# Moving one in six weight low-part splits of the expert layer from the vector engine to GpSimd, with a second completion semaphore and new wait counts

A Trainium2 kernel in raw Bass, reviewed for correctness before it was run.

## The reference

~~~python
import math
import jax, jax.numpy as jnp
from jax import lax
import numpy as np
D_MODEL = 1024
BATCH = 1
SEQ = 256
DEPTH = 2
D_MIX = D_MODEL
HG_HEADS = 4
HG_WIDTH = D_MIX // 4
HG_HEAD_DIM = HG_WIDTH // HG_HEADS
HG_KEY_DIM = 64
HG_CHUNK = 16
LRU_WIDTH = D_MIX // 4
LRU_BLOCKS = 4
LRU_BLOCK_DIM = LRU_WIDTH // LRU_BLOCKS
CONV_WIDTH = 4
LRU_C = 8.0
DA_WIDTH = D_MIX - HG_WIDTH - LRU_WIDTH
DA_HEADS = 4
DA_HEAD_DIM = DA_WIDTH // (2 * DA_HEADS)
Q_BLOCK = 128
D_FF = 3584
N_EXPERTS = 8
TOP_K = 2
N_DENSE = (DEPTH + 1) // 2
N_MOE = DEPTH // 2
DN_ALPHA = (2.0 * DEPTH) ** 0.25
DN_BETA = (8.0 * DEPTH) ** -0.25
EPS = 1e-5
PROJ_SIZES = (HG_HEADS * HG_KEY_DIM, HG_HEADS * HG_KEY_DIM, HG_WIDTH, HG_WIDTH,
              LRU_WIDTH, LRU_WIDTH, DA_WIDTH, DA_WIDTH, DA_WIDTH)
PROJ_SPLITS = tuple(sum(PROJ_SIZES[:i + 1]) for i in range(len(PROJ_SIZES) - 1))
D_PROJ = sum(PROJ_SIZES)
kernel_name = 'hybrid_hgrn2_rglru_diffattn_moe_deepnorm'
def _layer_norm(x, g, b):
    xf = x.astype(jnp.float32)
    mu = jnp.mean(xf, axis=-1, keepdims=True)
    var = jnp.mean(jnp.square(xf - mu), axis=-1, keepdims=True)
    y = (xf - mu) * lax.rsqrt(var + EPS) * g.astype(jnp.float32) + b.astype(jnp.float32)
    return y.astype(x.dtype)
def _rms_heads(x, g, n_heads):
    B, S, W = x.shape
    xf = x.astype(jnp.float32).reshape(B, S, n_heads, W // n_heads)
    xf = xf * lax.rsqrt(jnp.mean(jnp.square(xf), axis=-1, keepdims=True) + EPS)
    return xf.reshape(B, S, W) * g.astype(jnp.float32)
def _hgrn2(q_raw, f_raw, i_raw, g_raw, lb, norm_g):
    B, S, _ = q_raw.shape
    H, DK, DV, C = HG_HEADS, HG_KEY_DIM, HG_HEAD_DIM, HG_CHUNK
    N = S // C
    z = f_raw.astype(jnp.float32)
    lbv = lb.astype(jnp.float32)
    logf = jnp.log(lbv + (1.0 - lbv) * jax.nn.sigmoid(z))
    k = (1.0 - lbv) * jax.nn.sigmoid(-z)
    q = jax.nn.silu(q_raw.astype(jnp.float32))
    v = i_raw.astype(jnp.float32)
    def to_chunks(t, d):
        return t.reshape(B, N, C, H, d).transpose(0, 3, 1, 2, 4)
    q, logf, k, v = to_chunks(q, DK), to_chunks(logf, DK), to_chunks(k, DK), to_chunks(v, DV)
    b = jnp.cumsum(logf, axis=3)
    causal = jnp.tril(jnp.ones((C, C), dtype=bool))[:, :, None]
    rel = b[:, :, :, :, None, :] - b[:, :, :, None, :, :]
    decay = jnp.exp(jnp.where(causal, rel, -jnp.inf))
    scores = jnp.einsum('bhntk,bhnsk,bhntsk->bhnts', q, k, decay)
    o_intra = jnp.einsum('bhnts,bhnsv->bhntv', scores, v)
    b_last = b[:, :, :, -1:, :]
    u = jnp.einsum('bhnsk,bhnsv->bhnkv', k * jnp.exp(b_last - b), v)
    chunk_decay = jnp.exp(b_last[:, :, :, 0, :])
    def step(state, inp):
        d_n, u_n = inp
        return d_n[..., None] * state + u_n, state
    _, s_in = lax.scan(step, jnp.zeros((B, H, DK, DV), jnp.float32),
                       (jnp.moveaxis(chunk_decay, 2, 0), jnp.moveaxis(u, 2, 0)))
    s_in = jnp.moveaxis(s_in, 0, 2)
    o_inter = jnp.einsum('bhntk,bhnkv->bhntv', q * jnp.exp(b), s_in)
    o = (o_intra + o_inter).transpose(0, 2, 3, 1, 4).reshape(B, S, H * DV)
    return _rms_heads(o, norm_g, H) * jax.nn.silu(g_raw.astype(jnp.float32))
def _linear_combine(c1, c2):
    a1, b1 = c1
    a2, b2 = c2
    return a1 * a2, a2 * b1 + b2
def _rglru_block(x_raw, gate_raw, conv_w, conv_b, wa, ba, wx, bx, lam):
    B, S, W = x_raw.shape
    xc = lax.conv_general_dilated(x_raw, conv_w[:, None, :], window_strides=(1,),
                                  padding=[(CONV_WIDTH - 1, 0)],
                                  dimension_numbers=('NWC', 'WIO', 'NWC'),
                                  feature_group_count=W) + conv_b
    xb = xc.reshape(B, S, LRU_BLOCKS, LRU_BLOCK_DIM)
    r = jax.nn.sigmoid((jnp.einsum('bsgi,gij->bsgj', xb, wa).reshape(B, S, W) + ba).astype(jnp.float32))
    i = jax.nn.sigmoid((jnp.einsum('bsgi,gij->bsgj', xb, wx).reshape(B, S, W) + bx).astype(jnp.float32))
    log_a = LRU_C * r * jax.nn.log_sigmoid(lam.astype(jnp.float32))
    a = jnp.exp(log_a)
    u = jnp.sqrt(-jnp.expm1(2.0 * log_a)) * i * xc.astype(jnp.float32)
    _, h = lax.associative_scan(_linear_combine, (a, u), axis=1)
    return h * jax.nn.gelu(gate_raw.astype(jnp.float32))
def _diff_attention(q_raw, k_raw, v_raw, lq1, lk1, lq2, lk2, norm_g, layer):
    B, S, _ = q_raw.shape
    H, d = DA_HEADS, DA_HEAD_DIM
    lam_init = 0.8 - 0.6 * math.exp(-0.3 * layer)
    lam = (jnp.exp(jnp.sum(lq1.astype(jnp.float32) * lk1.astype(jnp.float32)))
           - jnp.exp(jnp.sum(lq2.astype(jnp.float32) * lk2.astype(jnp.float32))) + lam_init)
    q = q_raw.reshape(B, S, H, 2, d).transpose(0, 2, 3, 1, 4)
    k = k_raw.reshape(B, S, H, 2, d).transpose(0, 2, 3, 1, 4)
    v = v_raw.reshape(B, S, H, 2 * d).transpose(0, 2, 1, 3)
    scale = d ** -0.5
    outs = []
    for blk in range(S // Q_BLOCK):
        s0 = blk * Q_BLOCK
        s1 = s0 + Q_BLOCK
        sc = jnp.einsum('bhcqd,bhckd->bhcqk', q[:, :, :, s0:s1], k[:, :, :, :s1]).astype(jnp.float32) * scale
        mask = jnp.arange(s1)[None, :] <= (s0 + jnp.arange(Q_BLOCK))[:, None]
        p = jax.nn.softmax(jnp.where(mask, sc, -jnp.inf), axis=-1)
        w = p[:, :, 0] - lam * p[:, :, 1]
        outs.append(jnp.einsum('bhqk,bhkv->bhqv', w.astype(v.dtype), v[:, :, :s1]))
    o = jnp.concatenate(outs, axis=2).transpose(0, 2, 1, 3).reshape(B, S, H * 2 * d)
    return _rms_heads(o, norm_g, H) * (1.0 - lam_init)
def _mixer(x, w_in, w_out, lb, hg_norm_g, conv_w, conv_b, wa, ba, wx, bx, lru_lambda,
           lq1, lk1, lq2, lk2, da_norm_g, layer):
    proj = x @ w_in
    hq, hf, hi, hg, lx, lg, dq, dk, dv = jnp.split(proj, PROJ_SPLITS, axis=-1)
    o_hg = _hgrn2(hq, hf, hi, hg, lb, hg_norm_g)
    o_lru = _rglru_block(lx, lg, conv_w, conv_b, wa, ba, wx, bx, lru_lambda)
    o_da = _diff_attention(dq, dk, dv, lq1, lk1, lq2, lk2, da_norm_g, layer)
    o = jnp.concatenate([o_hg, o_lru, o_da], axis=-1).astype(x.dtype)
    return o @ w_out
def _swiglu(x, wg, wu, wd):
    return (jax.nn.silu(x @ wg) * (x @ wu)) @ wd
def _moe(x, router_w, wg, wu, wd):
    B, S, D = x.shape
    xf = x.reshape(B * S, D)
    logits = (xf @ router_w).astype(jnp.float32)
    top_v, top_i = lax.top_k(logits, TOP_K)
    gates = jax.nn.softmax(top_v, axis=-1)
    combine = jnp.sum(jax.nn.one_hot(top_i, N_EXPERTS, dtype=jnp.float32) * gates[..., None], axis=1)
    y = jnp.zeros_like(xf)
    for e in range(N_EXPERTS):
        y = y + combine[:, e:e + 1].astype(x.dtype) * _swiglu(xf, wg[e], wu[e], wd[e])
    return y.reshape(B, S, D)
def setup_inputs(seed: int = 0) -> dict:
    key = jax.random.key(seed)
    ks = jax.random.split(key, 28)
    def nrm(k, shape, scale):
        return jax.random.normal(k, shape, jnp.float32) * scale
    u = jax.random.uniform(ks[11], (DEPTH, LRU_WIDTH), jnp.float32, 0.9, 0.999)
    s = u ** (1.0 / LRU_C)
    return {
        'x': nrm(ks[0], (BATCH, SEQ, D_MODEL), 1.0),
        'w_in': nrm(ks[1], (DEPTH, D_MODEL, D_PROJ), D_MODEL ** -0.5),
        'w_out': nrm(ks[2], (DEPTH, D_MIX, D_MODEL), DN_BETA * D_MIX ** -0.5),
        'hg_lb_logits': nrm(ks[3], (DEPTH, HG_HEADS * HG_KEY_DIM), 0.5),
        'hg_norm_g': 1.0 + nrm(ks[4], (DEPTH, HG_WIDTH), 0.02),
        'lru_conv_w': nrm(ks[5], (DEPTH, CONV_WIDTH, LRU_WIDTH), CONV_WIDTH ** -0.5),
        'lru_conv_b': nrm(ks[6], (DEPTH, LRU_WIDTH), 0.01),
        'lru_wa': nrm(ks[7], (DEPTH, LRU_BLOCKS, LRU_BLOCK_DIM, LRU_BLOCK_DIM), LRU_BLOCK_DIM ** -0.5),
        'lru_ba': nrm(ks[8], (DEPTH, LRU_WIDTH), 0.01),
        'lru_wx': nrm(ks[9], (DEPTH, LRU_BLOCKS, LRU_BLOCK_DIM, LRU_BLOCK_DIM), LRU_BLOCK_DIM ** -0.5),
        'lru_bx': nrm(ks[10], (DEPTH, LRU_WIDTH), 0.01),
        'lru_lambda': jnp.log(s) - jnp.log1p(-s),
        'da_lq1': nrm(ks[12], (DEPTH, DA_HEAD_DIM), 0.1),
        'da_lk1': nrm(ks[13], (DEPTH, DA_HEAD_DIM), 0.1),
        'da_lq2': nrm(ks[14], (DEPTH, DA_HEAD_DIM), 0.1),
        'da_lk2': nrm(ks[15], (DEPTH, DA_HEAD_DIM), 0.1),
        'da_norm_g': 1.0 + nrm(ks[16], (DEPTH, DA_WIDTH), 0.02),
        'ln1_g': 1.0 + nrm(ks[17], (DEPTH, D_MODEL), 0.02),
        'ln1_b': nrm(ks[18], (DEPTH, D_MODEL), 0.02),
        'ln2_g': 1.0 + nrm(ks[19], (DEPTH, D_MODEL), 0.02),
        'ln2_b': nrm(ks[20], (DEPTH, D_MODEL), 0.02),
        'ffn_wg': nrm(ks[21], (N_DENSE, D_MODEL, D_FF), D_MODEL ** -0.5),
        'ffn_wu': nrm(ks[22], (N_DENSE, D_MODEL, D_FF), D_MODEL ** -0.5),
        'ffn_wd': nrm(ks[23], (N_DENSE, D_FF, D_MODEL), DN_BETA * D_FF ** -0.5),
        'router_w': nrm(ks[24], (N_MOE, D_MODEL, N_EXPERTS), D_MODEL ** -0.5),
        'moe_wg': nrm(ks[25], (N_MOE, N_EXPERTS, D_MODEL, D_FF), D_MODEL ** -0.5),
        'moe_wu': nrm(ks[26], (N_MOE, N_EXPERTS, D_MODEL, D_FF), D_MODEL ** -0.5),
        'moe_wd': nrm(ks[27], (N_MOE, N_EXPERTS, D_FF, D_MODEL), DN_BETA * D_FF ** -0.5),
    }
def reference(x, w_in, w_out, hg_lb_logits, hg_norm_g, lru_conv_w, lru_conv_b, lru_wa, lru_ba,
              lru_wx, lru_bx, lru_lambda, da_lq1, da_lk1, da_lq2, da_lk2, da_norm_g,
              ln1_g, ln1_b, ln2_g, ln2_b, ffn_wg, ffn_wu, ffn_wd, router_w, moe_wg, moe_wu, moe_wd):
    lb_p = jax.nn.softmax(hg_lb_logits.astype(jnp.float32), axis=0)
    lb_all = jnp.cumsum(lb_p, axis=0) - lb_p[0:1]
    for l in range(DEPTH):
        h = _mixer(x, w_in[l], w_out[l], lb_all[l], hg_norm_g[l], lru_conv_w[l], lru_conv_b[l],
                   lru_wa[l], lru_ba[l], lru_wx[l], lru_bx[l], lru_lambda[l],
                   da_lq1[l], da_lk1[l], da_lq2[l], da_lk2[l], da_norm_g[l], l)
        x = _layer_norm(DN_ALPHA * x + h, ln1_g[l], ln1_b[l])
        j = l // 2
        if l % 2 == 0:
            f = _swiglu(x, ffn_wg[j], ffn_wu[j], ffn_wd[j])
        else:
            f = _moe(x, router_w[j], moe_wg[j], moe_wu[j], moe_wd[j])
        x = _layer_norm(DN_ALPHA * x + f, ln2_g[l], ln2_b[l])
    return x
_drawn_inputs = setup_inputs
def setup_inputs(seed=0):
    import zlib
    import numpy as np
    out = dict(_drawn_inputs(seed))
    spreads = {}
    factors = {'hg_lb_logits': 3.98,
     'hg_norm_g': 22.731,
     'lru_conv_b': 6.298,
     'lru_ba': 200.0,
     'lru_bx': 176.546,
     'da_norm_g': 6.408}
    for name, (base, spread) in spreads.items():
        noise = np.random.default_rng([zlib.crc32(name.encode()), seed]).standard_normal(out[name].shape)
        drawn = base * np.exp(spread * noise) if base else spread * noise
        out[name] = __import__('jax').numpy.asarray(drawn.astype(out[name].dtype))
    for name, factor in factors.items():
        out[name] = (out[name] * factor).astype(out[name].dtype)
    return out
~~~

## The kernel before

This version passed the check below.

Parts that the change does not touch are left out, as marked.

~~~python
import math
from contextlib import ExitStack
import concourse.bass as bass
from concourse import mybir
P = 128
SLOT_RAW = 6
SLOT_SPLIT = 3
PIECE = 2048
FAR = -3.0e38
def decoder_trunk(nc, x, w_in, w_out, hg_lb_logits, hg_norm_g, lru_conv_w, lru_conv_b, lru_wa, lru_ba,
                  lru_wx, lru_bx, lru_lambda, da_lq1, da_lk1, da_lq2, da_lk2, da_norm_g,
                  ln1_g, ln1_b, ln2_g, ln2_b, ffn_wg, ffn_wu, ffn_wd, router_w, moe_wg, moe_wu, moe_wd, out):
    f32, f32r, bf16 = mybir.dt.float32, mybir.dt.float32r, mybir.dt.bfloat16
    i8, i32, u32 = mybir.dt.int8, mybir.dt.int32, mybir.dt.uint32
    ALU, ACT, AX = mybir.AluOpType, mybir.ActivationFunctionType, mybir.AxisListType.X
    _, SEQ, D = x.shape
    DEPTH = w_in.shape[0]
    TB = SEQ // P
    DC = D // P
    NCOL = w_in.shape[2] // 256
    F = ffn_wg.shape[2]
    FB = F // 512
    E = moe_wg.shape[1]
    TOP_K = 2
    HALF = P // 2
    HEAVY, OVER = 4, 4
    LIGHT = E - HEAVY
    FULL = HEAVY + OVER
    COLS = FULL + LIGHT
    ALPHA = (2.0 * DEPTH) ** 0.25
    EPS = 1e-5
    DA_HEADS, DA_DIM, HG_DIM = 4, 64, 64
    HG_LEVELS = 9
    assert (SEQ, D, DEPTH, NCOL, FB * 512, E) == (256, 1024, 2, 12, F, 8)
    HQ, HF, HI, HG, LX, LG, DQ, DK, DV = 0, 1, 2, 3, 4, 5, 6, 8, 10
    ORDER = [HQ, HF, LX, LG, HI, DQ, DQ + 1, DK, DK + 1, HG, DV, DV + 1]
    TOKEN_MAJOR = (HI, HG, DV, DV + 1)
    OUT_ORDER = [1, 0, 2, 3]
    N_MIX = NCOL + len(OUT_ORDER)
    N_FFN = 6 * FB
# ... lines 41 to 46 left out
    C_LB, C_HGN, C_CW, C_CB, C_BA, C_BX, C_LAM, C_DAN, N_VEC = 0, 4, 8, 24, 28, 32, 36, 40, 48
    ctx = ExitStack()
    with ctx:
        def sb(name, shape, dt=f32, where=ctx):
            return where.enter_context(nc.sbuf_tensor(name, shape, dt))
        def sem(name):
            return ctx.enter_context(nc.semaphore(name))
# ... lines 54 to 147 left out
        best_f = sb("best_f", [P, TB, 8])
        hot = sb("hot", [P, TOP_K, TB, E])
        gates = sb("gates", [P, 4, TB])
        routed = sb("routed", [P, TB, E], bf16)
        combine = sb("combine", [P, TB, E])
        place = sb("place", [P, TB, E])
        size_key = sb("size_key", [P, E])
        above = sb("above", [P, E, E])
        order = sb("order", [P, E])
        cap = sb("cap", [P, E])
        over = sb("over", [P, 2, E])
        at_col = sb("at_col", [P, 2, E])
        sel = sb("sel", [P, 3, COLS, E])
        sel_off = sb("sel_off", [P, COLS, E])
        off = sb("off", [P, COLS])
        sel_tmp = sb("sel_tmp", [P, 2, TB, COLS, E])
        slot_gate = sb("slot_gate", [P, TB, COLS])
        slot_at = sb("slot_at", [P, TB, COLS])
        item_f = sb("item_f", [P, 1 + COLS])
        item_i = sb("item_i", [P, 1 + COLS], i32)
        gate_sb = sb("gate_sb", [P, 512])
        pick = sb("pick", [P, TB, P], f32r)
        pickT = sb("pickT", [P, SEQ], f32r)
        gate_tok = sb("gate_tok", [P, TB])
        gate_slot = sb("gate_slot", [P, 1])
        bank = [ctx.enter_context(nc.psum_tensor(f"bank{k}", [P, 512], f32)) for k in range(8)]
        full = [sem(f"full{k}") for k in range(SLOT_RAW)]
        hi_ready, lo_ready, used = sem("hi_ready"), sem("lo_ready"), sem("used")
        x_in = [sem(f"x_in{t}") for t in range(TB)]
        vec_in, gate_in, lam_in, norm_in, rw_in, stored = [
            sem(n) for n in "vec_in gate_in lam_in norm_in rw_in stored".split()]
        consts, consts2, lam_taken, vecT_done, vec_done, lam_exp, lam_done, lamB_done, lx_blank = [
            sem(n) for n in "consts consts2 lam_taken vecT_done vec_done lam_exp lam_done lamB_done lx_blank".split()]
        early_done, x_ready, xT_done, xT_hi_ready, xT_lo_ready, norm_used = [
            sem(n) for n in "early_done x_ready xT_done xT_hi_ready xT_lo_ready norm_used".split()]
        taken, f_ready, logf_done, qk_ready, rel_done, exp_done, side_done, level_done, level_taken = [
            sem(n) for n in ("taken f_ready logf_done qk_ready rel_done exp_done side_done "
                             "level_done level_taken").split()]
        xc_ready, gates_done, act_lru, tanh_done, root_in, root_done, gelu_in, gelu_sig, lru_out, lru_hi = [
            sem(n) for n in ("xc_ready gates_done act_lru tanh_done root_in root_done gelu_in gelu_sig "
                             "lru_out lru_hi").split()]
        score_done, score_taken, max_done, prob_done, ratio_done, w_done, wT_done, wT_taken = [
            sem(n) for n in "score_done score_taken max_done prob_done ratio_done w_done wT_done wT_taken".split()]
        hpv_done, hsq_done, hms_done, hstd_done, hgate_done, hout_done, hT_done, hT_hi_ready, mix_lo = [
            sem(n) for n in "hpv_done hsq_done hms_done hstd_done hgate_done hout_done hT_done hT_hi_ready mix_lo".split()]
        dpv_done, dsq_done, dms_done, dstd_done, dout_done, dT_done, dT_hi_ready = [
            sem(n) for n in "dpv_done dsq_done dms_done dstd_done dout_done dT_done dT_hi_ready".split()]
        soft_ready, decay_done, var_done, ln_std = [sem(n) for n in "soft_ready decay_done var_done ln_std".split()]
        d_silu, d_h, d_hi, d_lo, dense_early = [sem(n) for n in "d_silu d_h d_hi d_lo dense_early".split()]
        rw_hi_done, rw_split, logitT_done, logitT_taken, logit_done, gap_done, gap_exp = [
            sem(n) for n in "rw_hi_done rw_split logitT_done logitT_taken logit_done gap_done gap_exp".split()]
        routed_done, rank_done, items_done, xs_hi_done, xs_done = [
            sem(n) for n in "routed_done rank_done items_done xs_hi_done xs_done".split()]
        m_pick, m_pickT, m_slot, m_gath, m_xg_tok, m_xgT, m_xg_hi, m_xg_lo, m_back, m_acc = [
            sem(n) for n in "m_pick m_pickT m_slot m_gath m_xg_tok m_xgT m_xg_hi m_xg_lo m_back m_acc".split()]
        m_silu, m_h, m_T, m_T_hi, m_T_lo, m_y_hi, m_y_lo, m_gate, m_fold = [
            sem(n) for n in "m_silu m_h m_T m_T_hi m_T_lo m_y_hi m_y_lo m_gate m_fold".split()]
        dve_step, act_step, pool_step = sem("dve_step"), sem("act_step"), sem("pool_step")
        def ring(c, turns=0):
            return c % SLOT_RAW, c % SLOT_SPLIT, 16 * (c // SLOT_RAW + 1) + 16 * turns, c + SLOT_RAW * turns
        actT = [t[:, :].rearrange("p (c t) -> p c t", c=DC) for t in (actT_hi, actT_lo)]
        xg = [t[:, 0:DC * P].rearrange("p (c t) -> p c t", c=DC) for t in (actT_hi, actT_lo)]
        hT = [t[:, 0:4 * P].rearrange("p (c t) -> p c t", c=4) for t in (mixT_hi, mixT_lo)]
        x_half = [xg[0][:, :, 0:HALF], xg[0][:, :, HALF:P]]
        h_half = [hT[0][:, :, 0:HALF], hT[0][:, :, HALF:P]]
        def half_rows(b):
            return b[:, 0:4 * HALF].rearrange("p (c t) -> p c t", c=4)
        def half_cols(b):
            return b[:, :].rearrange("p (c t) -> p c t", c=4)[:, :, 0:HALF]
        mixT = [t[:, :].rearrange("p (c t) -> p c t", c=DC) for t in (mixT_hi, mixT_lo)]
        def xT_part(k, q):
            return actT[k][:, 4 * (q % 2):4 * (q % 2) + 4, q // 2 * P:(q // 2 + 1) * P]
        def round_heads(r):
            return (1, (2 * r, 2 * r + 1)) if r < 2 else (0, tuple(range(DA_HEADS)))
        in_v = w_in.rearrange("l (c p) (b n) -> l b p c n", p=P, n=256)
        out_v = w_out.rearrange("l (q c p) n -> l q p c n", p=P, c=2)
        up_v = [w[0].rearrange("(c p) (b n) -> b p c n", p=P, n=256) for w in (ffn_wg, ffn_wu)]
        down_v = ffn_wd[0].rearrange("(q c p) n -> q p c n", p=P, c=2)
        moe_up_v = [w[0].rearrange("e (c p) (b n) -> e b p c n", p=P, n=512) for w in (moe_wg, moe_wu)]
        moe_down_v = moe_wd[0].rearrange("e (q c p) n -> (e q) p c n", p=P, c=2)
        block = ctx.enter_context(nc.Block())
        @block.sync
        def _(sp):
            def load(c, src, turns=0, reuse=True):
                slot, _, _, n = ring(c, turns)
                if reuse:
                    sp.wait_ge(lo_ready, n - SLOT_RAW + 1)
                dst = raw[slot][:, :].rearrange("p (c n) -> p c n", c=src.shape[1])
                sp.dma_start(dst, src).then_inc(full[slot], 16)
            def load_vectors():
                rows = [(hg_lb_logits, C_LB, 4), (hg_norm_g, C_HGN, 4), (lru_conv_b, C_CB, 4), (lru_ba, C_BA, 4),
                        (lru_bx, C_BX, 4), (lru_lambda, C_LAM, 4), (da_norm_g, C_DAN, 8)]
                for v, at, n in rows:
                    sp.dma_start(vec_rows[at:at + n, :], v.rearrange("l (c p) -> (l c) p", p=P)).then_inc(vec_in, 16)
                sp.dma_start(vec_rows[C_CW:C_CW + 16, :],
                             lru_conv_w.rearrange("l j (c p) -> (l j c) p", p=P)).then_inc(vec_in, 16)
                for k, v in enumerate((da_lq1, da_lk1, da_lq2, da_lk2)):
                    sp.dma_start(lam_rows[:, k, :], v.rearrange("(a l) d -> a (l d)", a=1)).then_inc(lam_in, 16)
            def load_router():
                sp.dma_start(rw[:, :, :], router_w[0].rearrange("(c p) e -> p c e", p=P)).then_inc(rw_in, 16)
            def load_mixer(l):
                for j in range(NCOL):
                    load(MIX0[l] + j, in_v[l, ORDER[j]], reuse=MIX0[l] + j >= SLOT_RAW)
                    if l == 0 and j == 0:
                        for t in range(TB):
                            sp.dma_start(xres[:, t, :], x[0, t * P:(t + 1) * P, :]).then_inc(x_in[t], 16)
                    if l == 0 and j == 2:
                        load_vectors()
                for j, q in enumerate(OUT_ORDER):
                    load(MIX0[l] + NCOL + j, out_v[l, q])
            def load_up(c, m, e, b, turns):
                for h in range(2):
                    load(c + h, moe_up_v[m][e, b, :, 4 * h:4 * h + 4, :], turns)
            def load_down(c, e, b, turns):
                for h in range(2):
                    load(c + h, moe_down_v[2 * FB * e + 2 * b + h], turns)
            def load_blocks(e, i, last):
                load_up(ITEM0, 1, e, 1, FB * i)
                load_down(ITEM0 + 2, e, 0, FB * i)
                with sp.Fori(2, FB) as fb:
                    turns = FB * i + fb - 2
                    load_up(ITEM0 + 4, 0, e, fb, turns)
# ... lines 270 to 278 left out
            load_mixer(0)
            with sp.Fori(0, FB) as fb:
                for h in range(2):
                    for m in range(2):
# ... lines 283 to 286 left out
            load_mixer(1)
            load_up(MOE0, 0, 0, 0, 0)
            load_up(MOE0 + 2, 1, 0, 0, 0)
            load_up(MOE0 + 4, 0, 0, 1, 0)
            load_blocks(0, 0, False)
            sp.wait_ge(items_done, 1)
            last_full = sp.value_load(item_i[0:1, 0:1], min_val=HEAVY - 1, max_val=FULL - 1)
            with sp.Fori(0, last_full) as i:
                e = sp.value_load(item_i[0:1, bass.ds(i + 1, 1)], min_val=0, max_val=E - 1)
                e_next = sp.value_load(item_i[0:1, bass.ds(i + 2, 1)], min_val=0, max_val=E - 1)
                load_seam(e, e_next, i)
                load_blocks(e_next, i + 1, False)
            e = sp.value_load(item_i[0:1, bass.ds(last_full + 1, 1)], min_val=0, max_val=E - 1)
            e_next = sp.value_load(item_i[0:1, 1 + FULL:2 + FULL], min_val=0, max_val=E - 1)
            load_seam(e, e_next, last_full)
            load_blocks(e_next, last_full + 1, False)
# ... lines 303 to 311 left out
            for q in range(2 * TB):
                sp.wait_ge(x_ready, 2 * TB * (2 * DEPTH - 1) + q + 1)
                cols = slice(q % 2 * 512, (q % 2 + 1) * 512)
                sp.dma_start(out[0, q // 2 * P:(q // 2 + 1) * P, cols], xres[:, q // 2, cols]).then_inc(stored, 16)
            sp.wait_ge(stored, 16 * 2 * TB)
        @block.gpsimd
        def _(pool):
# ... lines 319 to 364 left out
                    part = fold[HALF * r:HALF * r + HALF, HALF * c:HALF * c + HALF]
                    step(pool.tensor_copy(part, ident[HALF * r:HALF * r + HALF, HALF * r:HALF * r + HALF]))
                step(pool.iota(iota_half[:, :], pattern=[[0, 2], [1, HALF]], base=0, channel_multiplier=0,
                               allow_small_or_imprecise_dtypes=True))
                step(pool.iota(tie[:, :], pattern=[[-1, E]], base=E - 1, channel_multiplier=0,
                               allow_small_or_imprecise_dtypes=True))
                step(pool.memset(tie[:, 0:1], 64.0 * SEQ))
                step(pool.memset(before[:, :], 1.0))
                select(before[:, :], [[1, P]], ALU.is_gt, 0, -1)
                pool.iota(iota_row[:, :], pattern=[[1, P]], base=0, channel_multiplier=0,
                          allow_small_or_imprecise_dtypes=True).then_inc(consts2, 1)
                pool.wait_ge(soft_ready, 1)
                step(pool.tensor_tensor(soft[:, 0, :], soft[:, 0, :], soft[:, 1, :], ALU.mult))
                step(pool.tensor_tensor(soft[:, 1, :], soft[:, 0, :], soft[:, 0, :], ALU.mult))
                step(pool.tensor_scalar(soft[:, 2, :], soft[:, 1, :], 1.0 / 19, 1.0 / 17, ALU.mult, ALU.add))
                for k in range(15, 0, -2):
                    step(pool.tensor_tensor(soft[:, 2, :], soft[:, 2, :], soft[:, 1, :], ALU.mult))
                    step(pool.tensor_scalar(soft[:, 2, :], soft[:, 2, :], 1.0 / k, None, ALU.add))
                step(pool.tensor_tensor(soft[:, 2, :], soft[:, 2, :], soft[:, 0, :], ALU.mult))
                step(pool.tensor_scalar(soft[:, 2, :], soft[:, 2, :], -2.0, None, ALU.mult))
                step(pool.tensor_tensor(decay[:, :], soft[:, 2, :], soft[:, 3, :], ALU.add))
                for l in range(DEPTH):
                    lam_init = 0.8 - 0.6 * math.exp(-0.3 * l)
                    step(pool.tensor_scalar(da_g[:, 4 * l:4 * l + 4], vec[:, C_DAN + 4 * l:C_DAN + 4 * l + 4],
                                            1.0 - lam_init, None, ALU.mult))
                step(pool.tensor_scalar(decay_neg[:, :], decay[:, :], -8.0, None, ALU.mult))
                pool.tensor_scalar(decay[:, :], decay[:, :], 8.0, None, ALU.mult).then_inc(decay_done, 1)
        @block.tensor
        def _(pe):
            def product(o, a, b, first, last):
                pe.matmul(o, a[0], b[0], start=first, stop=False, skip_group_check=True)
                pe.matmul(o, a[1], b[0], start=False, stop=False, skip_group_check=True)
                return pe.matmul(o, a[0], b[1], start=False, stop=last, skip_group_check=True)
            def piece(c, width, turns=0):
                _, k, _, n = ring(c, turns)
                pe.wait_ge(lo_ready, n + 1)
                return [t[:, :].rearrange("p (c n) -> p c n", n=width) for t in (w_hi[k], w_lo[k])]
            def keep_clock(k, times, width=512):
                for _ in range(times):
                    pe.matmul(bank[k][:, 0:width], zeros[:, :], keep[0][:, 0:width] if width > P else zeros[:, :],
                              start=True, stop=True)
            def transpose_x(n):
                for q in range(2 * TB):
                    t, h = q // 2, q % 2
                    if n == 0:
                        pe.wait_ge(x_in[t], 16)
                        pe.wait_ge(consts, 1)
                    else:
                        pe.wait_ge(x_ready, 2 * TB * (n - 1) + q + 1)
                    for c in range(4):
                        last = pe.transpose(bank[q][:, c * P:(c + 1) * P],
                                            xres[:, t, (4 * h + c) * P:(4 * h + c + 1) * P], ident[:, :])
                    last.then_inc(xT_done, 1)
                pe.wait_ge(xT_lo_ready, 2 * TB * (n + 1))
            def project(l, j):
                w = piece(MIX0[l] + j, 256)
                if j >= 4:
                    pe.wait_ge(taken, NCOL * l + j - 3)
                for g in range(2):
                    for c in range(DC):
                        if ORDER[j] in TOKEN_MAJOR:
                            a = [t[:, c, g * P:(g + 1) * P] for t in actT]
                            b = [t[:, c, :] for t in w]
                        else:
                            a = [t[:, c, g * P:(g + 1) * P] for t in w]
                            b = [t[:, c, :] for t in actT]
                        last = product(bank[j % 4][:, g * 256:(g + 1) * 256], a, b, c == 0, c == DC - 1)
                last.then_inc(used, 1)
            def level(l, m):
                if m == 0:
                    pe.wait_ge(qk_ready, l + 1)
                    a, b = hk[:, :], hq[:, :]
                else:
                    pe.wait_ge(side_done, 8 * l + m)
                    a = b = side[m % 2]
                    pe.wait_ge(level_taken, HG_LEVELS * l + m)
                w = 1 << max(m - 1, 0)
                for h in range(2):
                    r = slice(64 * h, 64 * h + 64)
                    for c in range(2):
# ... lines 445 to 448 left out
                        for t in range(TB):
                            q = 2 * t + c
                            s = slice(c * SEQ + t * P, c * SEQ + (t + 1) * P)
                            if m == 0:
                                last = pe.matmul(bank[4 + h][:, q * P:(q + 1) * P], a[r, s], b[r, s],
                                                 start=True, stop=True)
                            else:
                                odd = b[r, s].rearrange("p (n two w) -> p n two w", two=2, w=w)[:, :, 1, :]
                                o = bank[4 + h][:, q * 64:(q + 1) * 64].rearrange("p (n w) -> p n w", w=w)
# ... lines 458 to 491 left out
            def out_project(l, j, between=None):
                w = piece(MIX0[l] + NCOL + j, D)
                for c in range(2):
                    for t in range(TB):
                        last = out_part(w, j, c, t)
                    if c == 0 and between is not None:
                        between(l)
                last.then_inc(used, 1)
            def out_project_attention(l):
                for t in range(TB):
                    for j in (2, 3):
# ... lines 503 to 507 left out
                        if t == 1:
                            last.then_inc(used, 1)
                    if t == 0:
                        last.then_inc(early_done, 1)
# ... lines 512 to 528 left out
            for l in range(DEPTH):
# ... lines 530 to 593 left out
                with pe.Fori(0, FB) as fb:
                    for k in range(4):
                        w = piece(DENSE0 + k, 256, fb)
                        for g in range(2):
                            for c in range(DC):
                                last = product(bank[k][:, g * SEQ:(g + 1) * SEQ],
                                               [t[:, c, g * P:(g + 1) * P] for t in w],
                                               [t[:, c, :] for t in actT], c == 0, c == DC - 1)
                        last.then_inc(used, 1)
                    for h in range(2):
                        w = piece(DENSE0 + 4 + h, D, fb)
                        pe.wait_ge(d_lo, 2 * fb + h + 1)
                        for t in range(TB):
# ... lines 607 to 611 left out
                            if t == 0:
                                last.then_inc(dense_early, 1)
                        last.then_inc(used, 1)
            pe.wait_ge(rw_split, 1)
            for c in range(DC):
# ... lines 617 to 632 left out
            def up(c, m, turns, full, new=None):
                for h in range(2):
# ... lines 635 to 637 left out
                    for k in range(4):
# ... lines 639 to 641 left out
                        else:
                            pe.matmul(bank[m][:, :], xg[0][:, 4 * h + k, :], w[0][:, k, :], start=h + k == 0,
                                      stop=False, skip_group_check=True)
                            last = pe.matmul(bank[m][:, :], xg[0][:, 4 * h + k, :], w[1][:, k, :], start=False,
                                             stop=h + k == 4, skip_group_check=True)
                    last.then_inc(used, 1)
            def gate_fold(g):
                pe.wait_ge(m_gate, g)
# ... lines 650 to 659 left out
            def down(c, n, turns, full, end=False):
                pe.wait_ge(m_T_lo, n)
                for h in range(2):
                    w = piece(c + h, D, turns)
                    for k in range(2):
                        for m in range(2):
# ... lines 666 to 668 left out
                            else:
                                pe.matmul(bank[4 + m][:, :], hT[0][:, 2 * h + k, :], v[0], start=False, stop=False,
                                          skip_group_check=True)
                                last = pe.matmul(bank[4 + m][:, :], hT[0][:, 2 * h + k, :], v[1], start=False,
                                                 stop=end and h + k == 2, skip_group_check=True)
                    last.then_inc(used, 1)
            def gather(n):
                pe.wait_ge(m_pick, n)
# ... lines 677 to 748 left out
            up(MOE0 + 4, 0, 0, True)
            pe.wait_ge(items_done, 1)
            last_full = pe.value_load(item_i[0:1, 0:1], min_val=HEAVY - 1, max_val=FULL - 1)
            with pe.Fori(0, last_full) as i:
# ... lines 753 to 772 left out
        def _(act):
# ... lines 774 to 778 left out
            def hi(c, turns=0):
                slot, k, landed, n = ring(c, turns)
                act.wait_ge(full[slot], landed)
                if c >= SLOT_SPLIT:
                    act.wait_ge(used, n - SLOT_SPLIT + 1)
                act.activation(w_hi[k][:, :], raw[slot][:, :], ACT.Copy).then_inc(hi_ready, 1)
            def xT_hi(n):
                for q in range(2 * TB):
# ... lines 787 to 810 left out
            for l in range(DEPTH):
# ... lines 812 to 816 left out
                for j in range(NCOL):
                    hi(MIX0[l] + j + 3)
                    act.wait_ge(used, MIX0[l] + j + 1)
                    b = bank[j % 4]
                    b3 = b[:, :].rearrange("p (t n) -> p t n", t=2)
# ... lines 822 to 935 left out
                with act.Fori(0, FB) as fb:
                    def hidden(h):
                        act.wait_ge(used, DENSE0 + 2 * h + 2 + SLOT_RAW * fb)
                        act.activation(hid_sig[:, :], bank[2 * h][:, :], ACT.Silu).then_inc(d_silu, 1)
                        act.wait_ge(d_h, 2 * fb + h + 1)
# ... lines 941 to 955 left out
            def silu(n, done):
                act.wait_ge(used, done)
                act.activation(hid_sig[:, :], bank[0][:, :], ACT.Silu).then_inc(m_silu, 1)
            def gate_copy(g, done):
                act.wait_ge(used, done)
                act.activation(gate_sb[:, :], bank[0][:, :], ACT.Copy).then_inc(m_gate, 1)
            def silu_fold(g):
# ... lines 963 to 987 left out
            def output(n, done):
                act.wait_ge(used, done)
                act.wait_ge(m_slot, n)
                for k in range(2):
# ... lines 992 to 1004 left out
            def middle(c, n, turns, full, g=None, next_item=None):
# ... lines 1006 to 1014 left out
                if full:
                    silu(n + 1, c + 4 + SLOT_RAW * turns)
                else:
                    silu_fold(g)
            def seam(i, full, next_full, g_next=None):
# ... lines 1020 to 1027 left out
                if next_full:
                    silu(FB * i + FB + 1, SEAM0 + 4 + N_FFN * i)
                else:
                    silu_fold(g_next + 1)
                hi(SEAM0 + 7, FB * i)
# ... lines 1033 to 1037 left out
            def full_item(i):
                start_item(i, True)
                with act.Fori(2, FB - 1) as fb:
                    middle(ITEM0 + 4, FB * i + fb, FB * i + fb - 2, True)
                middle(SEAM0 - 6, FB * i + FB - 1, FB * i, True, None, i + 2)
# ... lines 1043 to 1045 left out
            for k in range(3, 6):
                hi(MOE0 + k)
            silu(1, MOE0 + 4)
            hi(MOE0 + 6)
            hi(MOE0 + 7)
            act.wait_ge(items_done, 1)
            last_full = act.value_load(item_i[0:1, 0:1], min_val=HEAVY - 1, max_val=FULL - 1)
            with act.Fori(0, last_full) as i:
                full_item(i)
                seam(i, True, True)
            full_item(last_full)
            seam(last_full, True, False, 0)
            with act.Fori(0, LIGHT - 1) as j:
                i = last_full + j + 1
                start_item(i, False, FB * j)
                with act.Fori(2, FB - 1) as fb:
                    middle(ITEM0 + 4, FB * i + fb, FB * i + fb - 2, False, FB * j + fb + 1)
                middle(SEAM0 - 6, FB * i + FB - 1, FB * i, False, FB * j + FB, i + 2)
                seam(i, False, False, FB * j + FB)
            i = last_full + LIGHT
            start_item(i, False, FB * (LIGHT - 1))
            with act.Fori(2, FB) as fb:
                middle(ITEM0 + 4, FB * i + fb, FB * i + fb - 2, False, FB * (LIGHT - 1) + fb + 1)
            hi(SEAM0 + 1, FB * i)
            turned(FB * i + FB, False)
            output(i + 1, SEAM0 + 2 + N_FFN * i)
            for t in range(TB):
                norm_std(3, t)
        @block.vector
        def _(dve):
            count = [0]
            def step(ins):
                count[0] += 1
                ins.then_inc(dve_step, 1)
                dve.wait_ge(dve_step, count[0])
            def lo(c, turns=0):
                slot, k, _, n = ring(c, turns)
                dve.wait_ge(hi_ready, n + 1)
                dve.tensor_tensor(w_lo[k][:, :], raw[slot][:, :], w_hi[k][:, :].bitcast(f32),
                                  ALU.subtract).then_inc(lo_ready, 1)
            def mark(ins):
                count[0] += 1
                ins.then_inc(dve_step, 1)
                return count[0]
            def xT_lo_part(n, q):
                dve.wait_ge(xT_hi_ready, 2 * TB * n + q + 1)
                dve.tensor_tensor(xT_part(1, q), bank[q][:, :].rearrange("p (c t) -> p c t", c=4),
                                  xT_part(0, q).bitcast(f32), ALU.subtract).then_inc(xT_lo_ready, 1)
            def xT_lo(n):
                for q in range(2 * TB):
                    xT_lo_part(n, q)
            def half(t, h):
                return xres[:, t, h * 512:(h + 1) * 512]
            def norm_statistics(n, t, first=None):
                if first is not None:
                    made = [mark(dve.scalar_tensor_tensor(half(t, h), half(t, h), ALPHA, bank[first + 2 * t + h][:, :],
                                                          ALU.mult, ALU.add)) for h in range(2)]
                for h in range(2):
                    if first is not None:
                        dve.wait_ge(dve_step, made[h])
                    last = mark(dve.bn_stats(stats[:, t, h, :], half(t, h)))
                dve.wait_ge(dve_step, last)
                dve.bn_aggr(mean_var[:, t, :], stats[:, t, :, :].rearrange("p a b -> p (a b)")).then_inc(var_done, 1)
            def norm_apply(n, t):
                dve.wait_ge(norm_in, 32 * (n + 1))
                dve.wait_ge(var_done, TB * n + t + 1)
                made = [mark(dve.scalar_tensor_tensor(half(t, h), half(t, h), mean_var[:, t, 0:1],
                                                      norm_gb[:, 0, h * 512:(h + 1) * 512], ALU.subtract, ALU.mult))
                        for h in range(2)]
                dve.wait_ge(ln_std, TB * n + t + 1)
# ... lines 1116 to 1121 left out
            def residual_norm(n, first, early, early_count, count_used):
                dve.wait_ge(early, early_count)
                norm_statistics(n, 0, first)
                norm_apply(n, 0)
                dve.wait_ge(used, count_used)
                norm_statistics(n, 1, first)
                norm_apply(n, 1)
# ... lines 1129 to 1131 left out
            def relative(l, m):
                h = 1 << (m - 1)
                r = run[0 if h <= 8 else 1 if h <= 32 else 2]
                v, o = [t[:, :].rearrange("p (b two h) -> p b two h", two=2, h=h) for t in (r, rel[m % 2])]
                edge = v[:, :, 0, h - 1:h].to_broadcast((P, 2 * SEQ // (2 * h), h))
                dve.tensor_tensor(o[:, :, 0, :], edge, v[:, :, 0, :], ALU.subtract)
                dve.tensor_tensor(o[:, :, 1, :], v[:, :, 1, :], edge, ALU.subtract).then_inc(rel_done, 1)
            def sides(l, m):
                h = 1 << (m - 1)
# ... lines 1141 to 1240 left out
            for l in range(DEPTH):
# ... lines 1242 to 1287 left out
                for m in range(1, HG_LEVELS):
# ... lines 1289 to 1315 left out
                    if m == 6:
                        dve.wait_ge(lru_hi, l + 1)
                        s = slice(2 * SEQ, 4 * SEQ)
                        dve.tensor_tensor(mixT_lo[:, s], lr[:, :], mixT_hi[:, s].bitcast(f32),
                                          ALU.subtract).then_inc(mix_lo, 1)
                    if m in (6, 7):
                        masked_scores(l, m - 6)
# ... lines 1323 to 1369 left out
                if l == DEPTH - 1:
                    dve.wait_ge(rw_hi_done, 1)
                    dve.tensor_tensor(rw_lo[:, :, :], rw[:, :, :], rw_hi[:, :, :].bitcast(f32),
                                      ALU.subtract).then_inc(rw_split, 1)
                residual_norm(2 * l, 0, early_done, l + 1, m0 + N_MIX)
                lo(m0 + N_MIX + 1)
                if l:
                    continue
                with dve.Fori(0, FB) as fb:
                    def hidden(h):
# ... lines 1380 to 1383 left out
                        dve.tensor_tensor(mixT_lo[:, s], hid2[h][:, :], mixT_hi[:, s].bitcast(f32),
                                          ALU.subtract).then_inc(d_lo, 1)
                    for k in range(2, 5):
                        lo(DENSE0 + k, fb)
# ... lines 1388 to 1393 left out
            def x_lo(t):
                dve.wait_ge(xs_hi_done, t + 1)
                dve.tensor_tensor(xs_lo[:, t, :], xres[:, t, :], xs_hi[:, t, :].bitcast(f32),
                                  ALU.subtract).then_inc(xs_done, 1)
            lo(MOE0 + 2)
            dve.wait_ge(logitT_done, 1)
# ... lines 1400 to 1405 left out
            dve.wait_ge(dve_step, last)
            dve.tensor_tensor(gates[:, 3, :], best[:, :, 1], best[:, :, 0], ALU.subtract).then_inc(gap_done, 1)
            for t in range(TB):
                last = mark(dve.max_index(best_at[:, t, :], best[:, t, :], logit[:, t, :]))
# ... lines 1410 to 1445 left out
            def order_overflow():
# ... lines 1447 to 1464 left out
                step(dve.reduce_sum(item_f[:, 1:1 + COLS], sel_off[:, :, :], axis=AX))
                dve.tensor_copy(item_i[:, :], item_f[:, :]).then_inc(items_done, 1)
            def order_slots():
                shape = (P, TB, COLS, E)
# ... lines 1469 to 1479 left out
            def turned(n, full):
                dve.wait_ge(m_T_hi, n)
                if full:
                    dve.tensor_tensor(mixT_lo[:, 0:512], bank[2][:, :], mixT_hi[:, 0:512].bitcast(f32),
                                      ALU.subtract).then_inc(m_T_lo, 1)
                else:
                    dve.tensor_tensor(h_half[1], half_rows(bank[2]), h_half[0].bitcast(f32),
                                      ALU.subtract).then_inc(m_T_lo, 1)
            def choose(col, slots):
                for t in range(TB):
                    dve.tensor_scalar(pick[:, t, :], slots, slot_at[:, t, col], None, ALU.is_equal)
                dve.tensor_copy(gate_tok[:, :], slot_gate[:, :, col].rearrange("p t a -> p (t a)")).then_inc(m_pick, 1)
            def gathered(n, full):
                for k in range(2):
                    s = slice(k * 512, (k + 1) * 512)
                    dve.wait_ge(m_xg_hi, 2 * n + k - 1)
                    if full:
                        dve.tensor_tensor(actT_lo[:, s], bank[6 + k][:, :], actT_hi[:, s].bitcast(f32),
                                          ALU.subtract).then_inc(m_xg_lo, 1)
                    else:
                        q = slice(4 * k, 4 * k + 4)
                        dve.tensor_tensor(x_half[1][:, q, :], half_cols(bank[6 + k]), x_half[0][:, q, :].bitcast(f32),
                                          ALU.subtract).then_inc(m_xg_lo, 1)
            def output(n):
                for k in range(2):
                    s = slice(k * 512, (k + 1) * 512)
                    dve.wait_ge(m_y_hi, 2 * n + k - 1)
                    dve.scalar_tensor_tensor(y_lo[:, s], bank[4 + k][:, :], gate_slot[:, :],
                                             y_hi[:, s].bitcast(f32), ALU.mult, ALU.subtract).then_inc(m_y_lo, 1)
            def accumulate(i):
                for q in range(2 * TB):
# ... lines 1511 to 1556 left out
            lo(MOE0 + 7)
            dve.wait_ge(items_done, 1)
            last_full = dve.value_load(item_i[0:1, 0:1], min_val=HEAVY - 1, max_val=FULL - 1)
            with dve.Fori(0, last_full) as i:
# ... lines 1561 to 1587 left out
_INS = ["x", "w_in", "w_out", "hg_lb_logits", "hg_norm_g", "lru_conv_w", "lru_conv_b", "lru_wa", "lru_ba",
        "lru_wx", "lru_bx", "lru_lambda", "da_lq1", "da_lk1", "da_lq2", "da_lk2", "da_norm_g",
        "ln1_g", "ln1_b", "ln2_g", "ln2_b", "ffn_wg", "ffn_wu", "ffn_wd", "router_w", "moe_wg", "moe_wu", "moe_wd"]
def kernel(**inputs):
# ... lines 1592 to 1596 left out
    for name in _INS:
        a = np.ascontiguousarray(inputs[name])
        arrays[f"in_{name}"] = a
        args.append(nc.dram_tensor(f"in_{name}", a.shape, mybir.dt.from_np(a.dtype), kind="ExternalInput").ap())
    args.append(nc.dram_tensor("out_x", inputs["x"].shape, mybir.dt.float32, kind="ExternalOutput").ap())
# ... lines 1602 to 1605 left out
~~~

## The change

Each weight piece is split into a high part on the scalar engine and a low part, `raw - w_hi`, on the vector engine. In the expert layer the change gives every sixth piece, starting at `POOL0 = MOE0 + 3`, to GpSimd to relieve the vector engine. GpSimd signals these pieces on `lo_pool`, the vector engine skips them, and `lo_sem` and `lo_count` tell the loader and the tensor engine which semaphore and count mean that a given piece is split.

~~~diff
--- before.py
+++ after.py
@@ -171,9 +171,9 @@
         gate_tok = sb("gate_tok", [P, TB])
         gate_slot = sb("gate_slot", [P, 1])
         bank = [ctx.enter_context(nc.psum_tensor(f"bank{k}", [P, 512], f32)) for k in range(8)]
         full = [sem(f"full{k}") for k in range(SLOT_RAW)]
-        hi_ready, lo_ready, used = sem("hi_ready"), sem("lo_ready"), sem("used")
+        hi_ready, lo_ready, lo_pool, used = sem("hi_ready"), sem("lo_ready"), sem("lo_pool"), sem("used")
         x_in = [sem(f"x_in{t}") for t in range(TB)]
         vec_in, gate_in, lam_in, norm_in, rw_in, stored = [
             sem(n) for n in "vec_in gate_in lam_in norm_in rw_in stored".split()]
         consts, consts2, lam_taken, vecT_done, vec_done, lam_exp, lam_done, lamB_done, lx_blank = [
@@ -204,8 +204,19 @@
             sem(n) for n in "m_silu m_h m_T m_T_hi m_T_lo m_y_hi m_y_lo m_gate m_fold".split()]
         dve_step, act_step, pool_step = sem("dve_step"), sem("act_step"), sem("pool_step")
         def ring(c, turns=0):
             return c % SLOT_RAW, c % SLOT_SPLIT, 16 * (c // SLOT_RAW + 1) + 16 * turns, c + SLOT_RAW * turns
+        POOL0 = MOE0 + 3
+        def of_pool(c):
+            return c >= POOL0 and (c - POOL0) % SLOT_RAW == 0
+        def lo_count(c, turns=0):
+            if of_pool(c):
+                return (c - POOL0) // SLOT_RAW + 1 + turns
+            if c < POOL0:
+                return c + 1 + SLOT_RAW * turns
+            return c - (c - POOL0 - 1) // SLOT_RAW + (SLOT_RAW - 1) * turns
+        def lo_sem(c):
+            return lo_pool if of_pool(c) else lo_ready
         actT = [t[:, :].rearrange("p (c t) -> p c t", c=DC) for t in (actT_hi, actT_lo)]
         xg = [t[:, 0:DC * P].rearrange("p (c t) -> p c t", c=DC) for t in (actT_hi, actT_lo)]
         hT = [t[:, 0:4 * P].rearrange("p (c t) -> p c t", c=4) for t in (mixT_hi, mixT_lo)]
         x_half = [xg[0][:, :, 0:HALF], xg[0][:, :, HALF:P]]
@@ -228,11 +239,11 @@
         block = ctx.enter_context(nc.Block())
         @block.sync
         def _(sp):
             def load(c, src, turns=0, reuse=True):
-                slot, _, _, n = ring(c, turns)
+                slot = c % SLOT_RAW
                 if reuse:
-                    sp.wait_ge(lo_ready, n - SLOT_RAW + 1)
+                    sp.wait_ge(lo_sem(c - SLOT_RAW), lo_count(c - SLOT_RAW, turns))
                 dst = raw[slot][:, :].rearrange("p (c n) -> p c n", c=src.shape[1])
                 sp.dma_start(dst, src).then_inc(full[slot], 16)
             def load_vectors():
                 rows = [(hg_lb_logits, C_LB, 4), (hg_norm_g, C_HGN, 4), (lru_conv_b, C_CB, 4), (lru_ba, C_BA, 4),
@@ -388,17 +399,27 @@
                     step(pool.tensor_scalar(da_g[:, 4 * l:4 * l + 4], vec[:, C_DAN + 4 * l:C_DAN + 4 * l + 4],
                                             1.0 - lam_init, None, ALU.mult))
                 step(pool.tensor_scalar(decay_neg[:, :], decay[:, :], -8.0, None, ALU.mult))
                 pool.tensor_scalar(decay[:, :], decay[:, :], 8.0, None, ALU.mult).then_inc(decay_done, 1)
+            def lo(turns):
+                slot, k, _, n = ring(POOL0, turns)
+                pool.wait_ge(hi_ready, n + 1)
+                pool.tensor_tensor(w_lo[k][:, :], raw[slot][:, :], w_hi[k][:, :].bitcast(f32),
+                                   ALU.subtract).then_inc(lo_pool, 1)
+            lo(0)
+            pool.wait_ge(items_done, 1)
+            last_full = pool.value_load(item_i[0:1, 0:1], min_val=HEAVY - 1, max_val=FULL - 1)
+            with pool.Fori(1, FB * (last_full + LIGHT + 1)) as k:
+                lo(k)
         @block.tensor
         def _(pe):
             def product(o, a, b, first, last):
                 pe.matmul(o, a[0], b[0], start=first, stop=False, skip_group_check=True)
                 pe.matmul(o, a[1], b[0], start=False, stop=False, skip_group_check=True)
                 return pe.matmul(o, a[0], b[1], start=False, stop=last, skip_group_check=True)
             def piece(c, width, turns=0):
-                _, k, _, n = ring(c, turns)
-                pe.wait_ge(lo_ready, n + 1)
+                k = c % SLOT_SPLIT
+                pe.wait_ge(lo_sem(c), lo_count(c, turns))
                 return [t[:, :].rearrange("p (c n) -> p c n", n=width) for t in (w_hi[k], w_lo[k])]
             def keep_clock(k, times, width=512):
                 for _ in range(times):
                     pe.matmul(bank[k][:, 0:width], zeros[:, :], keep[0][:, 0:width] if width > P else zeros[:, :],
@@ -1079,8 +1100,10 @@
                 ins.then_inc(dve_step, 1)
                 dve.wait_ge(dve_step, count[0])
             def lo(c, turns=0):
                 slot, k, _, n = ring(c, turns)
+                if of_pool(c):
+                    return
                 dve.wait_ge(hi_ready, n + 1)
                 dve.tensor_tensor(w_lo[k][:, :], raw[slot][:, :], w_hi[k][:, :].bitcast(f32),
                                   ALU.subtract).then_inc(lo_ready, 1)
             def mark(ins):
~~~

## The check

The check is the build for the chip, then a run in the instruction-level simulator with its race detector on. The run must end, and the outputs must be finite and agree with the reference within bounds. The ways it can end:

A. it passes
B. a data race: two accesses to the same memory (SBUF, PSUM or DRAM) that nothing orders, a PSUM bank conflict among them
C. a semaphore race: a wait that different increments can meet, or an increment or clear that is not ordered with a wait and can change what the wait sees
D. deadlock or hang: instructions wait on each other for ever, whether the build finds the cycle, the simulator stops, or the run times out
E. NaN or inf turns up in an output or on the way
F. wrong values: finite, but they differ from the reference by more than the check allows
G. a read of memory that was never written or still holds another tile's data, or an access out of bounds
H. the build refuses the kernel: no space, an operand or instruction that the hardware rules do not allow, or a check of the builder such as low-precision accumulation
I. the chip stops the program with an error

## The review, before the run

**Numbers.** `N_MIX` is 16, FB is 7 and `N_FFN` is 42, so MOE0 is 16 + 42 + 16 = 74. Pieces must be consecutive, so ITEM0 follows the loads at `MOE0 + 4`: ITEM0 = MOE0 + 6 = 80. SEAM0 is then 114, and SEAM0 + 8 = 122 = ITEM0 + 42, which agrees. POOL0 is 77, always raw slot 5 and split slot 2.

**GpSimd trips.** `lo(0)` plus `pool.Fori(1, FB * (last_full + LIGHT + 1))` gives 7 splits per item for `last_full + 1 + LIGHT` items. Each item has 42 pieces, so the total matches. `lo_pool` reaches t + 1 after turn t, as `lo_count` says.

**Buffers around a GpSimd split.**
- Writing `w_lo[2]` for piece 77 waits for `hi_ready` 78. ACT's `hi(77)` waited for `used` 75, so PE has finished piece 74.
- `raw[5]` has landed because ACT waited on `full[5]` before incrementing `hi_ready`. It is reloaded only after `lo_pool`.
- `w_hi[2]` is rewritten for piece 80 after `used` 78. PE consumed piece 77 after `lo_pool` 1, so GpSimd's read has ended.
- GpSimd touches no PSUM, and each core stays in its own partitions.
- `item_i` is read after `items_done`.

**Semaphores.** `lo_ready` has only DVE as producer and `lo_pool` only GpSimd, each in order, so no wait can be met by the wrong increment.

**PE waits.** `piece` passes the consumed piece itself.
- c = 78 gives 78, c = 84 gives 83 and c = 114 gives 108. Each equals the number of non-GpSimd pieces up to c.
- Five more per turn is right for c above 77. Pieces below POOL0 with turns occur only in the dense layer, which ends at piece 57, where six per turn is right.

**Loader waits: the least trusted place.** `load` calls `lo_count(c - SLOT_RAW, turns)`. The branch is chosen on the static c - 6, but `turns` moves the real piece by 6·turns.
- `load_blocks` calls `load_up(ITEM0, 1, e, 1, FB * i)`. Here c - 6 is 74, below POOL0, so `return c + 1 + SLOT_RAW * turns` applies, counting six `lo_ready` increments per turn.
- Beyond POOL0 DVE gives only five per turn.
- For item 0 turns is 0, and the wait for 75 is right.
- For the second item, `load_blocks(e_next, i + 1, False)` with i = 0 has turns = 7. The load of piece 122 waits for `lo_ready` ≥ 75 + 42 = 117.
- The wanted piece is 74 + 42 = 116. Pieces 0 to 116 hold seven GpSimd pieces (77, 83, …, 113), so the right count is 110.
- Waiting longer does not help. All pieces before 122 give 122 − 8 = 114 increments, with 119 the eighth GpSimd piece. 117 needs pieces beyond 121, which this stopped SP queue must load.
- ACT then waits on `full[2]` for piece 122, DVE and GpSimd wait on `hi_ready`, and PE waits on `lo_ready`. Nothing moves.
- ITEM0 + 1 (c - 6 = 75) and ITEM0 + 2 (76) have the same error. ITEM0 + 3 maps to 77 and is right.

`last_full` is at least HEAVY − 1 = 3, so the SP loop always reaches this load. The error makes the wait too late, never too early, so no race precedes it.

**Build and numerics.** The subtraction has the same operands and dtypes as on DVE, and GpSimd touches only SBUF. One semaphore more stays below the 256 on the core that the Trainium skill's overview page gives, of which some are reserved. A refusal of the float32r output on GpSimd or of the computed loop bound is a small residual risk.

A 2%, B 1%, C 1%, D 92%, E 0.5%, F 0.5%, G 0.5%, H 2%, I 0.5%.

Forecast: D

## The result

The version deadlocked.

~~~text
DeadlockException: Deadlock detected!
simulate(): machine quiescent with 31 timeline(s) still parked — deadlock:
  core 0 I-1248: parked on SemWait { wait: SyncWait { sync_type: semaphore, id: 106, ant_name: Some("hi_ready"), wait_mode: sem_ge_reg, wait_value: None, wait_reg: Some("Pool_tmp_1245") }, receive_overhead_ns: 35 }
  core 0 I-3625: parked on DeviceAcquire { device: Engine { engine: PE, component: WAIT_STAGE }, role: OTHER, parts: DeviceParts { mask: 65535, mode: 0 } }
  core 0 I-3625: parked on SemWait { wait: SyncWait { sync_type: semaphore, id: 107, ant_name: Some("lo_ready"), wait_mode: sem_ge_reg, wait_value: None, wait_reg: Some("PE_tmp_3622") }, receive_overhead_ns: 29 }
  core 0 I-3626: parked on DeviceAcquire { device: Engine { engine: PE, component: WAIT_STAGE }, role: OTHER, parts: DeviceParts { mask: 65535, mode: 0 } }
  core 0 I-3627: parked on DeviceAcquire { device: Engine { engine: PE, component: WAIT_STAGE }, role: OTHER, parts: DeviceParts { mask: 65535, mode: 0 } }
  core 0 I-3628: parked on DeviceAcquire { device: Engine { engine: PE, component: WAIT_STAGE }, role: OTHER, parts: DeviceParts { mask: 65535, mode: 0 } }
  core 0 I-3629: parked on DeviceAcquire { device: Engine { engine: PE, component: WAIT_STAGE }, role: OTHER, parts: DeviceParts { mask: 65535, mode: 0 } }
  core 0 I-3630: parked on DeviceAcquire { device: Engine { engine: PE, component: WAIT_STAGE }, role: OTHER, parts: DeviceParts { mask: 65535, mode: 0 } }
  core 0 I-3631: parked on DeviceAcquire { device: Engine { engine: PE, component: WAIT_STAGE }, role: OTHER, parts: DeviceParts { mask: 65535, mode: 0 } }
  core 0 I-3632: parked on DeviceAcquire { device: Engine { engine: PE, component: WAIT_STAGE }, role: OTHER, parts: DeviceParts { mask: 65535, mode: 0 } }
  core 0 I-371: parked on SemWait { wait: SyncWait { sync_type: semaphore, id: 107, ant_name: Some("lo_ready"), wait_mode: sem_ge_reg, wait_value: None, wait_reg: Some("SP_tmp_368") }, receive_overhead_ns: 0 }
  core 0 I-5809: parked on SemWait { wait: SyncWait { sync_type: semaphore, id: 102, ant_name: Some("full2"), wait_mode: sem_ge_reg, wait_value: None, wait_reg: Some("Activation_tmp_5783") }, receive_overhead_ns: 4 }
  co
~~~

## The repair

A later version passed the same check. Against the failing version:

~~~diff
--- before.py
+++ after.py
@@ -206,19 +206,19 @@
         def ring(c, turns=0):
             return c % SLOT_RAW, c % SLOT_SPLIT, 16 * (c // SLOT_RAW + 1) + 16 * turns, c + SLOT_RAW * turns
         POOL0 = MOE0 + 3
         def of_pool(c):
             return c >= POOL0 and (c - POOL0) % SLOT_RAW == 0
         def lo_count(c, turns=0):
             if of_pool(c):
                 return (c - POOL0) // SLOT_RAW + 1 + turns
             if c < POOL0:
-                return c + 1 + SLOT_RAW * turns
+                return c + 1 + (SLOT_RAW if c < MOE0 else SLOT_RAW - 1) * turns
             return c - (c - POOL0 - 1) // SLOT_RAW + (SLOT_RAW - 1) * turns
         def lo_sem(c):
             return lo_pool if of_pool(c) else lo_ready
         actT = [t[:, :].rearrange("p (c t) -> p c t", c=DC) for t in (actT_hi, actT_lo)]
         xg = [t[:, 0:DC * P].rearrange("p (c t) -> p c t", c=DC) for t in (actT_hi, actT_lo)]
         hT = [t[:, 0:4 * P].rearrange("p (c t) -> p c t", c=4) for t in (mixT_hi, mixT_lo)]
         x_half = [xg[0][:, :, 0:HALF], xg[0][:, :, HALF:P]]
         h_half = [hT[0][:, :, 0:HALF], hT[0][:, :, HALF:P]]
         def half_rows(b):
~~~

## Why

The fault is in `lo_count`, in the branch `return c + 1 + SLOT_RAW * turns` under `if c < POOL0:`. `load` reaches it through `sp.wait_ge(lo_sem(c - SLOT_RAW), lo_count(c - SLOT_RAW, turns))`. The branch is chosen by the static index. The piece meant is that index plus 6 · turns, which may lie far beyond POOL0.

Piece numbers follow from the sizes, taking the pieces as consecutive. MOE0 is 16 + 42 + 16 = 74, POOL0 is 77 and ITEM0 is 80. In the expert layer GpSimd takes one piece in six, so `lo_ready` rises by five per turn, not six.

`load_blocks` begins with `load_up(ITEM0, 1, e, 1, FB * i)`. For its first load c − 6 is 74. With i = 0 the turns are 0 and the wait for 75 is right.

The next call is `load_blocks(e_next, i + 1, False)` in the first trip of the loader's loop, with turns = 7. The load of piece 122 waits for `lo_ready` ≥ 75 + 42 = 117. The piece it must follow is 116. Pieces 0 to 116 hold seven GpSimd pieces (77 to 113), so the right count is 110.

The loader issues in order, so only pieces 0 to 121 have been loaded. Eight of those 122 pieces are GpSimd's, so the vector engine can bring `lo_ready` to 114 at most. Reaching 117 needs pieces whose loads come after the stopped wait in the loader's own code.

The parked list agrees:
- The loader waits on `lo_ready` (`SP_tmp_368`).
- ACT waits on `full2`, and 122 mod 6 is 2.
- GpSimd waits on `hi_ready`, which ACT increments only after its `full` wait.
- PE waits on `lo_ready`. For piece 122 its own count is 80 + 35 = 115, which is correct but one above the 114 available.

So ACT waits for the loader. GpSimd and the vector engine's next split wait for ACT, PE waits for the split, and the loader waits for splits of pieces it has yet to load. In code order the loader's excessive wait comes first.

The same branch gives wrong counts for ITEM0 + 1 and ITEM0 + 2 (c − 6 = 75 and 76). ITEM0 + 3 maps to 77, which `of_pool` catches.

The repair's one changed line counts `SLOT_RAW` per turn below MOE0 and `SLOT_RAW - 1` from MOE0 up. For 74, 75 and 76 at seven turns it gives 110, 111 and 112. These are exactly the vector engine's splits up to pieces 116, 117 and 118. The dense layer's loads, whose static indices lie below MOE0, keep six per turn, which is right because GpSimd takes nothing there.

This is a cure. The wait is still there and now names the exact split that frees the raw slot, so no protection is lost. The later version passed the same check. Every other line of the repair's diff is context.

The message prints neither the wanted counts nor the loop trip, and the list is cut off. The vector engine's place and the pieces at which the loader, ACT and PE stand are therefore inferred from code, as are the exact values 117, 114 and 115. MOE0 and ITEM0 are defined in left-out lines and follow here from the sizes and the loads.

## On a chip

Yes: the wait asks for a count that the program cannot produce, so the chip would hang too (not run). This rests on the semaphore arithmetic in the code; the Trainium skill's page on debugging hangs names unsatisfiable semaphore waits as a cause of hangs.

## The review in hindsight

The forecast was right, and so was the cause. The deciding step was to look beyond the piece being loaded to the piece whose split the loader waits for: "The branch is chosen on the static c - 6, but `turns` moves the real piece by 6·turns." The review then set the wanted count (117) against the right one (110) and against the most that earlier loads could give (114). The last comparison turns a late wait into a deadlock.

It also predicted ACT on `full[2]`, GpSimd on `hi_ready` and PE on `lo_ready`, and the parked list shows all three. Its list of affected loads, ITEM0 to ITEM0 + 2, is the set whose counts the repair corrects. Checking PE's waits separately, and finding them right, kept the fault pinned on the loader. No real flaw shows.

## What to carry to other kernels

When one stream of completions is divided between two engines and two semaphores, recount every wait as a start value plus a rate per loop trip. The rate belongs to the trips that actually run, not to where the static index lies. Look hardest at waits on an earlier piece (`c - SLOT_RAW`), whose index can fall on the other side of the boundary from the piece being handled. Check both sides of each wait: at least the count that protects the buffer, and no more than can be produced without work that itself lies behind that wait.
